# A change to a kernel

A Trainium2 kernel in raw Bass. Each change is traced through the code before it is run; then its result is given, and at the end why.

## The inputs

From the reference program:

~~~python
D_MODEL = 2048
BATCH = 1
SEQ = 256
DEPTH = 2
FFN_HIDDEN = ((8 * D_MODEL + 3 * 256 - 1) // (3 * 256)) * 256
SC_WIDTH = D_MODEL // 2
SC_KERNEL = 3
DN_HEADS = 8
DN_HEAD_DIM = 128
DN_WIDTH = DN_HEADS * DN_HEAD_DIM
DN_CONV = 4
DN_CHUNK = 64
HY_WIDTHS = [SC_WIDTH, SC_WIDTH, SC_WIDTH, 3 * DN_WIDTH, DN_WIDTH, DN_HEADS, DN_HEADS]
HY_COLS = sum(HY_WIDTHS)
NSA_HEADS = 16
NSA_KV_HEADS = 4
NSA_HEAD_DIM = 128
NSA_KV_WIDTH = NSA_KV_HEADS * NSA_HEAD_DIM
CMP_BLOCK = 32
CMP_STRIDE = 16
CMP_HIDDEN = 2 * NSA_HEAD_DIM
SEL_BLOCK = 64
N_SELECT = 16
WINDOW = 512
SEL_Q_BLOCK = 16
WIN_Q_BLOCK = 128
NSA_WIDTHS = [NSA_HEADS * NSA_HEAD_DIM] + [NSA_KV_WIDTH] * 6 + [3 * NSA_HEADS]
NSA_COLS = sum(NSA_WIDTHS)
ATTN_SCALE = NSA_HEAD_DIM ** -0.5
ROPE_THETA = 10000.0
LN_EPS = 1e-5
NORM_EPS = 1e-6
NEG_INF = -1e30
DEEPNORM_ALPHA = (2 * DEPTH) ** 0.25
DEEPNORM_BETA = (8 * DEPTH) ** -0.25
N_EVEN = (DEPTH + 1) // 2
N_ODD = DEPTH // 2
~~~

The reference program's inputs, by name, type and shape:

~~~text
x: float32 [1, 256, 2048]
positions: int32 [1, 256]
ln_mix_g: float32 [2, 2048]
ln_mix_b: float32 [2, 2048]
ln_ffn_g: float32 [2, 2048]
ln_ffn_b: float32 [2, 2048]
ffn_w_in: float32 [2, 2048, 11264]
ffn_w_out: float32 [2, 5632, 2048]
hy_w_in: float32 [1, 2048, 7184]
sc_conv_w: float32 [1, 3, 1024]
dn_conv_w: float32 [1, 4, 3072]
dn_a_log: float32 [1, 8]
dn_dt_bias: float32 [1, 8]
dn_norm_w: float32 [1, 128]
hy_w_out: float32 [1, 2048, 2048]
nsa_w_in: float32 [1, 2048, 5168]
cmp_pos_k: float32 [1, 32, 128]
cmp_w1_k: float32 [1, 4096, 256]
cmp_w2_k: float32 [1, 256, 128]
cmp_pos_v: float32 [1, 32, 128]
cmp_w1_v: float32 [1, 4096, 256]
cmp_w2_v: float32 [1, 256, 128]
nsa_w_out: float32 [1, 2048, 2048]
~~~

## The kernel

This version passes the check below. Parts that the changes do not touch are left out, as marked.

~~~python
from contextlib import ExitStack
import numpy as np
import concourse.bass as bass
from concourse import mybir
F32 = mybir.dt.float32
F32R = mybir.dt.float32r
I32 = mybir.dt.int32
ALU = mybir.AluOpType
ACT = mybir.ActivationFunctionType
AX = mybir.AxisListType
ds = bass.ds
P = 128
D = 2048
KT = D // P
SEQ = 256
NT = SEQ // P
# ... lines 17 to 19 left out
CH = 512
# ... lines 21 to 23 left out
NH, NG = 16, 4
HPG = NH // NG
DH = 128
CMPB, STRIDE = 32, 16
NCMP = SEQ // STRIDE - CMPB // STRIDE + 1
# ... lines 29 to 61 left out
def trunk(nc, x_in, positions, ln_mix_g, ln_mix_b, ln_ffn_g, ln_ffn_b, ffn_w_in, ffn_w_out,
# ... lines 63 to 66 left out
    S, C = plan.slab, plan.chunk
    ctx = ExitStack()
    with ctx:
        def sem(name):
            return ctx.enter_context(nc.semaphore(name))
        place = [16512]
        def sb(name, shape, dt=F32, offset=None):
            size = 4 * int(np.prod(shape[1:]))
            if offset is None:
                offset = place[0]
                place[0] += (size + 31) // 32 * 32
            return nc.alloc_sbuf_tensor_at(name, shape, dt, offset=offset)
# ... lines 79 to 89 left out
        big_at = place[0]
# ... lines 91 to 93 left out
        gb_at = place[0]
        gb = sb("gb", [P, 2, D])
        ident = sb("ident", [P, P])
        ones = sb("ones", [P, P])
# ... lines 98 to 114 left out
        used = 0
        def part(n, shape_str=None, **kw):
            nonlocal used
            v = big[:, used:used + n]
            used += n
            assert used <= 12288
            return v.rearrange(shape_str, **kw) if shape_str else v
# ... lines 122 to 129 left out
        gb_flat = gb[:, :, :].rearrange("p a n -> p (a n)")
# ... lines 131 to 158 left out
        hid = yt_flat[:, 1024:2048].rearrange("p (t n) -> p t n", t=NT)
        used = 0
        qT = part(NH * SEQ, "p (h t) -> p h t", h=NH)
        ksT = part(2 * NG * SEQ, "p (b h t) -> p b h t", b=2, h=NG)
# ... lines 163 to 175 stand in the diff
        rope_a = yt_flat[:, 1024:2048].rearrange("p (t n) -> p t n", t=NT)
        rope_b = yt_flat[:, 2048:3072].rearrange("p (t n) -> p t n", t=NT)
        cosb = yt_flat[:, 3072:3328].rearrange("p (t n) -> p t n", t=NT)
        sinb = yt_flat[:, 3328:3584].rearrange("p (t n) -> p t n", t=NT)
        cosc = yt_flat[:, 3584:3712]
        sinc = yt_flat[:, 3712:3840]
        blk_sum = yt_flat[:, 0:CMPB * NCG].rearrange("p (l r) -> p l r", l=CMPB)
        angle = yt_flat[:, 2048:2240].rearrange("p (a n) -> p a n", a=3)
# ... lines 184 to 194 stand in the diff
        SLOT = 4 * 2048
        spare_at = [big_at + SLOT * k for k in range(6)] + [a_at] + [at_ + SLOT * k for at_ in (yt_at, xt_at, xt_at + 2 * SLOT) for k in range(2)]
        spare_hi = [sb(f"spare_hi{k}", [P, 1024], F32R, offset=v) for k, v in enumerate(spare_at)]
        spare_lo = [sb(f"spare_lo{k}", [P, 1024], F32R, offset=v + SLOT // 2) for k, v in enumerate(spare_at)]
# ... lines 199 to 203 left out
        halves_staged = sem("halves_staged")
        slab_in = [sem(f"slab_in{n}") for n in range(RAW_SLOTS)]
        first_in = [sem(f"first_in{n}") for n in range(RAW_SLOTS)]
        tile_w_in = [sem(f"tile_w_in{k}") for k in range(FINE)]
        tile_hi, tile_lo = sem("tile_hi"), sem("tile_lo")
        w_hi_ready, w_lo_ready = sem("w_hi_ready"), sem("w_lo_ready")
        half_used = sem("half_used")
        a_hi_ready, a_lo_ready = sem("a_hi_ready"), sem("a_lo_ready")
        pair_free = [sem(f"pair_free{n}") for n in range(2)]
        sp_ready = [sem(f"sp_ready{n}") for n in range(4)]
        sp_free = [sem(f"sp_free{n}") for n in range(4)]
        x_in_sem, xt_in, small_in, nsa_in, w2_in = sem("x_in_sem"), [sem(f"xt_in{q}") for q in range(8)], sem("small_in"), sem("nsa_in"), sem("w2_in")
        gb_in, out_done = sem("gb_in"), sem("out_done")
        consts, pool_chain, x_scaled = sem("consts"), sem("pool_chain"), sem("x_scaled")
        dve, act_done = sem("dve"), sem("act_done")
        var_ready, std_ready, nmr_ready, x_normed = sem("var_ready"), sem("std_ready"), sem("nmr_ready"), sem("x_normed")
        xt_hi_ready, xt_lo_ready = sem("xt_hi_ready"), sem("xt_lo_ready")
        stage_free, silu_done = sem("stage_free"), sem("silu_done")
        hT_ready = sem("hT_ready")
        bank_whole, xT_ready, yt_by_act, yt_by_dve = sem("bank_whole"), sem("xT_ready"), sem("yt_by_act"), sem("yt_by_dve")
        ident_ready, out_ready = sem("ident_ready"), sem("out_ready")
        out_by_pool = sem("out_by_pool")
        base_in_ready = sem("base_in_ready")
        gc_row_ready, gc_out, gc_in, beta_out, beta_in = sem("gc_row_ready"), sem("gc_out"), sem("gc_in"), sem("beta_out"), sem("beta_in")
        for_act, for_pe, from_act, gb_free = sem("for_act"), sem("for_pe"), sem("from_act"), sem("gb_free")
# ... lines 229 to 231 left out
        K, n_uses = {}, 0
        def uses(names):
            nonlocal n_uses
            for name in names:
                K[name] = n_uses
                n_uses += 1
# ... lines 238 to 250 left out
        for hh in range(2):
            uses([("ks", hh), ("qs", hh)])
        uses([("o", 0, hh) for hh in range(2)] + [("v", 1, hh) for hh in range(2)] + [("o", 1, hh) for hh in range(2)])
        uses([("y", t, hh) for t in range(NT) for hh in range(2)])
        uses([("gates",), ("kh",), ("kcmp",), ("kcmpT",), ("vh",)] + [("kv", 0, a) for a in range(2)])
        uses([("vcmp",)] + [("kv", 1, a) for a in range(2)])
        def scores_use(g, t):
# ... lines 258 to 280 stand in the diff
            return w_hi[:, h % HL_SLOTS, :].rearrange("p (k n) -> p k n", n=P)
        def softmax_row(t, n):
            return sm[:, (4 + n if t == 0 else 1 + n), :]
        def sp_bank(name):
            return bank[4 + K[name] % 4]
        def wait_sp(eng, name, i=None, per=0):
            eng.wait_ge(sp_ready[K[name] % 4], at(K[name] // 4 + 1, i, per // 4))
# ... lines 288 to 320 left out
        def wait_sp_read(eng, name):
            eng.wait_ge(sp_free[K[name] % 4], K[name] // 4 + 1)
# ... lines 323 to 328 left out
        def hands(names):
            nonlocal n_fp
            for name in names:
                n_fp += 1
                FP[name] = n_fp
        hands([("g",)])
        hands([("base", t, hh) for t, hh in units])
        for n in range(1, len(BLOCKS) - 1):
# ... lines 337 to 346 stand in the diff
            for name in names:
                n_fa += 1
                FA[name] = n_fa
        told([("scores", 0, 0, b) for b in range(3)])
        for g in range(NG):
            told([("scores", g, 1, b) for b in range(3)])
            if g < NG - 1:
                told([("rope", g + 1)] + [("scores", g + 1, 0, b) for b in range(3)])
        def exps_done(g, t, b):
            return 21 + 3 * (2 * g + t) + b + 1
        @block.sync
        def _(sp):
# ... lines 359 to 366 left out
            def small(name, w):
                lo = w.shape[-1] - P
# ... lines 369 to 439 left out
        def _(pool):
# ... lines 441 to 443 left out
            def own(ins):
                count[0] += 1
                ins.then_inc(pool_chain, 1)
                pool.wait_ge(pool_chain, count[0])
# ... lines 448 to 465 left out
            blocks = on_blocks[:, :, :].rearrange("p a (s c) -> p (a s) c", s=2)
# ... lines 467 to 474 left out
            pool.dma_start(norm_w, bcast(dn_norm_w[0], DH)).then_inc(small_in, 16)
# ... lines 476 to 487 left out
            pool.wait_ge(from_act, 1)
# ... lines 489 to 497 left out
            if stop != "l0":
# ... lines 499 to 512 left out
                pool.dma_start(misc_w[:, 0:64], bcast(inv_freq, DH // 2)).then_inc(nsa_in, 16)
# ... lines 514 to 516 left out
            if stop != "l0":
                pool.wait_ge(x_scaled, 2 * NT)
                for b, w in enumerate((cmp_w2_k, cmp_w2_v)):
                    pool.dma_start(w2[:, b, :, :], w[0].rearrange("(k p) n -> p k n", p=P)).then_inc(w2_in, 16)
# ... lines 521 to 527 left out
                pool.tensor_tensor(v, v, gb[:, 1, cols], ALU.add).then_inc(out_by_pool, 1)
# ... lines 529 to 537 left out
        def _(act):
            h_next = [0]
            def halves(count, i=None, per=0):
                for _ in range(count):
                    h = h_next[0]
                    if h >= 2 * total_slabs:
                        return
                    if h < 2 * RAW_SLOTS:
                        act.wait_ge((slab_in if h % 2 else first_in)[h // 2], 16)
                    elif h % 2 == 0:
                        act.wait_ge(slab_in[h // 2 % RAW_SLOTS], at(16 * (h // 2 // RAW_SLOTS + 1), i, 2 * per))
                    if before_in_slot[h] is not None:
                        act.wait_ge(half_used, at(before_in_slot[h] + 1, i, per))
                    if h in all_split:
                        act.wait_ge(a_lo_ready, all_split[h])
                    if h in gates_halves:
                        src = half_of(h).rearrange("p (k n) -> p k n", n=P)[:, :, P - N_GATES:]
                        act.activation(gates_of(h)[:, :, 0:N_GATES], src, ACT.Copy).then_inc(w_hi_ready, 1)
                    else:
                        act.activation(weights_of(h)[0], half_of(h), ACT.Copy).then_inc(w_hi_ready, 1)
                    h_next[0] += 1
# ... lines 559 to 563 left out
                act.wait_ge(half_used, at(chunk_end[c], i, 16 * per))
                return pair(c)
            def early_split(name, kt):
# ... lines 567 to 573 stand in the diff
                    if kt < n - EARLY[name]:
                        early_split(name, EARLY[name] + kt)
                    halves(1)
                for kt in range(EARLY[name], n):
                    halves(2 if kt < n - 2 else n - 1 - kt)
            def outer(name, n):
                src = outer_src(name)
                def split(kt, i=None):
# ... lines 582 to 584 left out
                    act.activation(a_hi[:, kt % 4, :], s_, ACT.Copy).then_inc(a_hi_ready, 1)
# ... lines 586 to 600 left out
            def root(n, t):
                act.wait_ge(var_ready, NT * n + t + 1)
                act.activation(rstd[:, t:t + 1], mv[:, t, 1:2], ACT.Sqrt, bias=eps_ln[:, :]).then_inc(std_ready, 1)
            def normalise(n, t):
                act.wait_ge(nmr_ready, NT * n + t + 1)
                for c in range(2):
                    v = x[:, t, c * D // 2:(c + 1) * D // 2]
                    act.activation(v, v, ACT.Identity, bias=nmr[:, t:t + 1], scale=rstd[:, t:t + 1]).then_inc(x_normed, 1)
            def turned_y(n, t, q):
# ... lines 610 to 612 left out
                for a in range(4):
                    kt = 4 * q + a
                    ins = act.activation(yt[:, kt, tok], src[:, a * P:(a + 1) * P], ACT.Identity,
                                         bias=lnT[:, 1, kt:kt + 1], scale=lnT[:, 0, kt:kt + 1])
                ins.then_inc(yt_by_act, 1)
            def turned_hi(n, t, q):
# ... lines 619 to 623 left out
                act.activation(xt_hi[:, kts, tok], yt[:, kts, tok], ACT.Copy).then_inc(xt_hi_ready, 1)
# ... lines 625 to 646 left out
            def ffn(layer):
                c0 = C[f"ffn{layer}"]
                def gate(c, n, i=None):
                    b = chunk_in(c, i, 2)
                    if n:
                        act.wait_ge(pair_free[(c - 1) % 2], at((c - 1) // 2 + 1, i, 2))
                    for t in range(NT):
                        ins = act.activation(sg[:, t, :], b[t][:, :], ACT.Silu)
                    ins.then_inc(pair_free[c % 2], 1)
# ... lines 656 to 703 left out
            def done(ins):
                n_from[0] += 1
                ins.then_inc(from_act, 1)
# ... lines 707 to 759 left out
            def put(name, dst, n=512):
                wait_sp(act, name)
                act.activation(dst, sp_bank(name)[:, 0:n].rearrange("p (h d) -> p h d", h=4), ACT.Copy)\
                   .then_inc(sp_free[K[name] % 4], 1)
# ... lines 764 to 777 left out
            for n, (t, hh) in enumerate(units):
                halves(1)
                act.wait_ge(for_act, 15 + n)
                for q in range(P // 32):
                    rows = slice(32 * q, 32 * q + 32)
# ... lines 783 to 793 left out
            for n in range(len(BLOCKS)):
# ... lines 795 to 805 left out
                if n < len(BLOCKS) - 1:
                    halves(1)
                    for t, hh in units:
                        name, T = ("tT", t, n, hh), tiles_of(t, hh)[3]
                        if n == len(BLOCKS) - 2:
                            wait_sp(act, name)
                            act.activation(T[0:H, :, 0:H], in_halves(sp_bank(name))[0:H], ACT.Copy).then_inc(sp_free[K[name] % 4], 1)
# ... lines 813 to 817 left out
            def squares(t, hh):
                n_ss = 19 + 2 * t + hh
                act.wait_ge(for_act, n_ss)
# ... lines 821 to 824 left out
                act.wait_ge(from_act, n_from[0])
                done(act.activation(sm[:, 11, 4 * hh:4 * hh + 4], sm[:, 10, 4 * hh:4 * hh + 4], ACT.Sqrt,
                                    bias=eps_nm[:, :], scale=1.0 / DH))
# ... lines 828 to 852 left out
            def rotary_tables():
                act.wait_ge(for_act, 23)
# ... lines 855 to 861 left out
            def keep_values(n, c):
# ... lines 863 to 865 left out
                ins.then_inc(pair_free[c % 2], 1)
# ... lines 867 to 880 left out
            act.activation(gates_out[0:2 * N_GATES], chunk_in(c)[0][0:2 * N_GATES, 0:SEQ], ACT.Copy).then_inc(pair_free[c % 2], 1)
            halves(4)
            wait_sp(act, ("gates",))
            act.activation(gates, sp_bank(("gates",))[:, 0:P].rearrange("p (t n) -> p t n", t=NT)[:, :, 0:N_GATES], ACT.Sigmoid)\
               .then_inc(sp_free[K[("gates",)] % 4], 1)
            def put_hT(name):
                wait_sp(act, name)
                act.activation(cmp_hT[:, :, 0:NCG], sp_bank(name)[:, 0:128].rearrange("p (k n) -> p k n", k=2)[:, :, 0:NCG],
                               ACT.Gelu_apprx_tanh).then_inc(sp_free[K[name] % 4], 1)
            def put_sums(c):
                act.activation(cmp_h[0:2 * NCG], chunk_in(c)[0][0:2 * NCG, 0:CMPH], ACT.Copy).then_inc(pair_free[c % 2], 1)
            def rope_stage(c, n_for):
                b = chunk_in(c)
                act.wait_ge(for_act, n_for)
                for t in range(NT):
                    ins = act.activation(rope_in[:, t, :], b[t][:, :], ACT.Copy)
                ins.then_inc(pair_free[c % 2], 1)
# ... lines 898 to 902 left out
            act.wait_ge(for_pe, FP[("blocks", 1)])
            rope_stage(C["kvk"], 23)
            halves(8)
            put_sums(C["w1v"])
            halves(3)
            wait_sp(act, ("kcmp",))
            put_hT(("vh",))
# ... lines 910 to 988 stand in the diff
            ln(2)
            ffn(1)
            root(3, 0)
            act.wait_ge(nmr_ready, NT * 3 + 1)
            v = x[:, 0, FIRST:]
            act.activation(v, v, ACT.Identity, bias=nmr[:, 0:1], scale=rstd[:, 0:1]).then_inc(x_normed, 1)
            root(3, 1)
        @block.vector
        def _(dv):
            h_next = [0]
            n_own, n_pe, n_act = [0], [0], [0]
            def own(ins, i=None, per=0):
                n_own[0] += 1
                ins.then_inc(dve, 1)
                dv.wait_ge(dve, at(n_own[0], i, per))
            def to_act(ins):
                n_act[0] += 1
                ins.then_inc(for_act, 1)
            marks = [0]
            def mark():
                marks[0] += 1
                return dv.memset(sm[:, 0, marks[0] % 16:marks[0] % 16 + 1], 0.0)
            def to_pe(ins, name):
                n_pe[0] += 1
                assert FP[name] == n_pe[0]
                ins.then_inc(for_pe, 1)
            def halves(count, i=None, per=0):
                for _ in range(count):
                    h = h_next[0]
                    if h >= 2 * total_slabs:
                        return
                    hi, lo = weights_of(h)
                    src = half_of(h)
                    if h in gates_halves:
                        src = src.rearrange("p (k n) -> p k n", n=P)[:, :, P - N_GATES:]
                        hi, lo = (gates_of(h)[:, :, n * N_GATES:(n + 1) * N_GATES] for n in range(2))
                    dv.wait_ge(w_hi_ready, at(h + 1, i, per))
                    dv.tensor_tensor(lo, src, hi.bitcast(F32), ALU.subtract).then_inc(w_lo_ready, 1)
                    h_next[0] += 1
# ... lines 1028 to 1037 left out
            def chunk_staged(c, i=None, per=0):
                dv.wait_ge(pair_free[c % 2], at(c // 2 + 1, i, per))
            def chunk_joined(c, n, dst, i=None, per=0):
# ... lines 1041 to 1043 left out
                ins.then_inc(pair_free[c % 2], 1)
                chunk_staged(c, i, per)
            def bc(ap, n):
                return ap.unsqueeze(1).to_broadcast([ap.shape[0], n, ap.shape[-1]])
            def over(ap, n):
                return ap.unsqueeze(2).to_broadcast([ap.shape[0], ap.shape[1], n])
            def early_split(name, kt):
                dv.wait_ge(a_hi_ready, A0[name] + kt + 1)
                dv.tensor_tensor(xt_lo[:, kt, :], outer_src(name)[:, kt, :], xt_hi[:, kt, :].bitcast(F32), ALU.subtract)\
                  .then_inc(a_lo_ready, 1)
# ... lines 1054 to 1217 left out
            for k in range(FINE):
                cols = slice(k % 2 * CH, (k % 2 + 1) * CH)
                hi, lo = weights_of(k // 2)
# ... lines 1221 to 1334 left out
            def sp_out(ins, name):
                ins.then_inc(sp_free[K[name] % 4], 1)
            def sp4(name):
                return sp_bank(name)[:, :].rearrange("p (h d) -> p h d", h=4)
# ... lines 1339 to 1419 left out
            for hh in range(2):
                _, AT, _, T, _, _ = tiles_of(1, hh)
                wait_sp(dv, ("ks", hh))
                for h in range(4):
                    n = 8 + 4 * hh + h
                    ins = dv.scalar_tensor_tensor(T[:, h, :], sp4(("ks", hh))[:, h, :], nbe[:, n:n + 1], T[:, h, :], ALU.mult, ALU.add)
# ... lines 1426 to 1428 left out
                wait_sp_read(dv, ("ks", hh))
# ... lines 1430 to 1439 left out
            def gated(t, hh):
                AT = tiles_of(t, hh)[1]
                n_from[0] += 2
                dv.wait_ge(from_act, n_from[0])
# ... lines 1444 to 1464 left out
            mark().then_inc(gb_free, 1)
# ... lines 1466 to 1470 left out
                return
            halves(1)
            for j in range(4):
# ... lines 1474 to 1479 stand in the diff
                for a in range(n.start, n.stop):
                    own(dv.tensor_copy(sm[r, 15, a:a + 1], misc_w[r, 64 + a:65 + a].bitcast(I32)))
                    own(dv.tensor_scalar(angle[r, a, :], misc_w[r, 0:64], sm[r, 15, a:a + 1], None, ALU.mult))
                av, tv = angle[r, n, :], turns[r, n, :]
                own(dv.tensor_scalar(tv, av, float(1 / (2 * np.pi)), ROUND, ALU.mult, ALU.add))
                own(dv.tensor_scalar(tv, tv, ROUND, None, ALU.subtract))
# ... lines 1486 to 1494 left out
            def block_sum(b, hf):
                lo = slice(16 * hf, 16 * hf + 16)
# ... lines 1497 to 1503 left out
                to_pe(dv.tensor_tensor(blk[b][:, :, NCG:], blk_sum, blk[b][:, :, 0:NCG].bitcast(F32), ALU.subtract), ("blocks", b))
# ... lines 1505 to 1512 left out
            dv.wait_ge(from_act, 21)
# ... lines 1514 to 1527 left out
            dv.wait_ge(for_pe, FP[("blocks", 1)])
            name = ("kcmp",)
            wait_sp(dv, name)
            kb = sp_bank(name)
            rows_ = slice(0, NCG)
            ra, rb = rope_a[rows_, 0, 0:DH], rope_b[rows_, 0, 0:DH]
            dv.tensor_tensor(ra, kb[rows_, 0:DH], cosc[rows_], ALU.mult)
            dv.tensor_tensor(rb[:, 0:hd], kb[rows_, hd:DH], sinc[rows_, 0:hd], ALU.mult)
# ... lines 1536 to 1541 stand in the diff
                for t in range(NT):
                    v = rope_in[:, t, :].rearrange("p (h d) -> p h d", h=4)
                    va = rope_a[:, t, :].rearrange("p (h d) -> p h d", h=4)
                    vb = rope_b[:, t, :].rearrange("p (h d) -> p h d", h=4)
                    dv.tensor_tensor(va, v, bc(cosb[:, t, :], 4), ALU.mult)
# ... lines 1547 to 1549 left out
                dv.wait_ge(for_act, n_act[0])
                dv.tensor_tensor(rope_a, rope_a, rope_b, ALU.add).then_inc(for_pe, 1)
            def put_T(k, dst):
                for a in range(2):
                    dv.wait_ge(sp_ready[(k + a) % 4], (k + a) // 4 + 1)
# ... lines 1555 to 1560 stand in the diff
                    sp_out(dv.tensor_copy(kcmpT[:, 0:NCG], sp_bank(name)[:, 0:NCG]), name)
                else:
                    put_T(K[("kv", 0, 0)], lambda a: ksT[:, 0, 2 * a:2 * a + 2, :])
                rope(C["kv"] if b else C["kvk"])
# ... lines 1565 to 1568 left out
            def before(g, t):
                return (g, 0) if t else (g - 1, 1)
            def scores(g, t):
                kn = (t + 1) * P
                nmax = softmax_row(t, 0)
# ... lines 1574 to 1579 left out
                for b in range(2):
                    v = sc_buf[t][b][:, 0:HPG * kn].rearrange("p (h n) -> p h n", h=HPG)
                    hp = HPG // (t + 1)
                    for k in range(t + 1):
                        name = ("s", g, t, b, k)
                        wait_sp(dv, name)
                        mask = neg_upper.rearrange("p a n -> p (a n)")[:, SEQ - kn:SEQ]
                        sp_out(dv.scalar_tensor_tensor(v[:, hp * k:hp * k + hp, :], sp_bank(name)[:, :].rearrange("p (h n) -> p h n", h=hp),
                                                       SCALE, bc(mask, hp), ALU.mult, ALU.add), name)
                    for k in range(t + 1):
                        wait_sp_read(dv, ("s", g, t, b, k))
# ... lines 1591 to 1618 stand in the diff
                put_T(K[("q", 2 * g)], lambda a: qT[:, 4 * g + 2 * a:4 * g + 2 * a + 2, :])
# ... lines 1620 to 1662 stand in the diff
            ffn(1)
            last_ln(3)
        @block.tensor
        def _(pe):
            n_pe = [0]
            def sp_use(name, i=None, per=0):
                k = K[name]
                if k >= 4:
                    pe.wait_ge(sp_free[k % 4], at(k // 4, i, per // 4))
                return bank[4 + k % 4]
            def sp_done(ins, name):
                ins.then_inc(sp_ready[K[name] % 4], 1)
            def handed(name):
                pe.wait_ge(for_pe, FP[name])
            def used(ins, h=None):
                ins.then_inc(half_used, 1)
            def passes(dst, l_hi, l_lo, r_hi, r_lo, start, stop, shared=False):
                pe.matmul(dst, l_hi, r_hi, start=start, stop=False, skip_group_check=shared)
                pe.matmul(dst, l_hi, r_lo, start=False, stop=False, skip_group_check=shared)
                return pe.matmul(dst, l_lo, r_hi, start=False, stop=stop, skip_group_check=shared)
            def half_in_wide(s, quad, hf, b, i=None, per=0):
                h = 2 * (s + quad) + hf
                pe.wait_ge(w_lo_ready, at(h + 1, i, 2 * per))
                hi, lo = weights_of(h)
# ... lines 1687 to 1693 left out
            def wide_chunk(s, c, i=None, per=0, m=None):
                if c >= 2:
                    pe.wait_ge(pair_free[c % 2], at(c // 2, i, per // 2))
# ... lines 1697 to 1705 left out
            def half_in_chunk(s, quad, hf, b, by_token, i=None, per=0):
                h = 2 * (s + quad) + hf
                pe.wait_ge(w_lo_ready, at(h + 1, i, 2 * per))
                for kk in range(2):
                    kt = 4 * quad + 2 * hf + kk
                    cols = slice(kk * CH, (kk + 1) * CH)
                    hi, lo = (w[:, cols] for w in weights_of(h))
# ... lines 1713 to 1722 left out
            def first_tile(k, b):
                hi, lo = (w[:, k % 2 * CH:(k % 2 + 1) * CH] for w in weights_of(k // 2))
# ... lines 1725 to 1743 left out
            def chunk(s, c, by_token, i=None, per=0, between=None, m=None, after=None):
                if c >= 2:
                    pe.wait_ge(pair_free[c % 2], at(c // 2, i, per // 2))
# ... lines 1747 to 1751 left out
            def small(s, c):
                if c >= 2:
                    pe.wait_ge(pair_free[c % 2], c // 2)
# ... lines 1755 to 1764 left out
            def both_parts(b, n, stacked, m, r_hi, r_lo, start, stop):
                def hi():
                    return pe.matmul(b[0:2 * m, 0:n], stacked[:, 0:2 * m], r_hi, start=start, stop=stop)
                def lo():
# ... lines 1769 to 1824 left out
            def outer_tile(name, norm, kt, tokens, i=None):
                pe.wait_ge(a_lo_ready, at(A0[name] + kt + 1, i, 4))
                hi, lo = act_tile(name, kt)
# ... lines 1828 to 1837 left out
            def outer_tail(name, norm, n):
                h0 = 2 * (S[name] + n - 2)
                for t in range(NT):
                    v = slice(t * P, (t + 1) * P)
                    outer_tile(name, norm, n - TAIL, [t])
                    for c in range(4):
                        hf, cols = c // 2, slice(c % 2 * CH, (c % 2 + 1) * CH)
                        for k in range(2):
                            kt, h = n - 2 + k, h0 + 2 * k + hf
                            hi, lo = act_tile(name, kt)
# ... lines 1848 to 1932 left out
            def transposes(name, srcs, rows=P):
                b = sp_use(name)
                for h, src in enumerate(srcs):
                    ins = pe.transpose(b[0:rows, h * P:(h + 1) * P], src, ident[:, :])
                sp_done(ins, name)
# ... lines 1938 to 2077 left out
            def hidden_T(name, c):
                pe.wait_ge(pair_free[c % 2], c // 2 + 1)
# ... lines 2080 to 2106 left out
            def compress(b_, after):
                s, c = (S["w1k"], C["w1k"]) if b_ == 0 else (S["w1v"], C["w1v"])
                pe.wait_ge(pair_free[c % 2], c // 2)
# ... lines 2110 to 2139 left out
            def scores(g, t):
# ... lines 2141 to 2149 left out
                kn = (t + 1) * P
                hp = HPG // (t + 1)
                for br in range(2):
                    for k in range(t + 1):
                        name = ("s", g, t, br, k)
                        b = sp_use(name)
# ... lines 2156 to 2190 stand in the diff
            n_q = [8]
            def fill(count):
                for _ in range(count):
                    if n_q[0] < 8 * NG:
                        j, m = divmod(n_q[0], 8)
                        c = C["q"] + j
                        if m == 0:
                            pe.wait_ge(pair_free[c % 2], c // 2)
                        half_in_chunk(S["q"] + 4 * j, m // 2, m % 2, pair(c), True)
                        n_q[0] += 1
                    else:
                        if n_out[0] == 0:
                            for c in (C["q"] + NG - 2, C["q"] + NG - 1):
                                pe.wait_ge(pair_free[c % 2], c // 2 + 1)
                        out_halves(1, 2, "out1")
            n_out[0] = 0
            fill(2)
            queries(0)
            fill(1)
            scores(0, 0)
# ... lines 2211 to 2236 stand in the diff
            ffn(1)
_INS = ['x', 'positions', 'ln_mix_g', 'ln_mix_b', 'ln_ffn_g', 'ln_ffn_b', 'ffn_w_in', 'ffn_w_out',
        'hy_w_in', 'sc_conv_w', 'dn_conv_w', 'dn_a_log', 'dn_dt_bias', 'dn_norm_w', 'hy_w_out',
# ... lines 2240 to 2271 left out
~~~

## The check

Each version is built for the chip and then run in the instruction-level simulator with its race detector on. The run must end, and the outputs must be finite and agree with the reference within bounds. A version can fail by a data race, a semaphore race, a deadlock, NaN or inf, wrong values, a read of memory that it has not written, or a refusal by the build. The simulator fills memory that was never written with NaN and refuses most reads of bytes that still belong to an earlier tile.

## Change 1, to the kernel above

~~~diff
--- before.py
+++ after.py
@@ -163,13 +163,14 @@
         gates_out = ksT[:, 0, 0, :]
         vs = part(2 * NT * 512, "p (b t n) -> p b t n", b=2, t=NT)
         kcT = part(2 * NG * SEQ, "p (b h t) -> p b h t", b=2, h=NG)
+        w2 = part(2 * 2 * DH, "p (b k n) -> p b k n", b=2, k=2)
+        cmp_hT = part(128, "p (k n) -> p k n", k=2)
         kcmpT = part(64)
-        vcmp = part(NG * DH, "p (g d) -> p g d", g=NG)
-        w2 = part(2 * 2 * DH, "p (b k n) -> p b k n", b=2, k=2)
+        assert used == 10944
+        used += NG * DH
         neg_cmp = part(NT * NCMP, "p (t n) -> p t n", t=NT)
         ok_cmp = part(NT * NCMP, "p (t n) -> p t n", t=NT)
         cmp_h = yt_flat[:, 3840:3840 + CMPH]
-        cmp_hT = part(128, "p (k n) -> p k n", k=2)
         neg_upper = part(2 * P, "p (a n) -> p a n", a=2)
         posT = part(2 * CMPB, "p (b l) -> p b l", b=2)
         rope_in = yt_flat[:, 0:1024].rearrange("p (t n) -> p t n", t=NT)
@@ -184,11 +185,24 @@
         turns = yt_flat[:, 2240:2432].rearrange("p (a n) -> p a n", a=3)
         sc_more = sb("sc_more", [P, 2048], offset=a_at)
         sc_buf = [[base[:, 1024 * n:1024 * n + 1024] for n in range(2)] for base in (gb_flat, sc_more)]
-        pT_buf = [gb_flat[:, 2048 + 1024 * n:3072 + 1024 * n].rearrange("p (k m) -> p k m", k=2) for n in range(2)]
         kc_flat = kcT.rearrange("p b h t -> p (b h t)")
-        o_buf = kc_flat[:, 0:512].rearrange("p (h d) -> p h d", h=HPG)
-        sc_cmp = [kc_flat[:, 512 + 64 * t:512 + 64 * t + HPG * NCMP].rearrange("p (h n) -> p h n", h=HPG) for t in range(NT)]
-        pT_cmp = kc_flat[:, 640:1152]
+        sc_cmp = [kc_flat[:, 64 * t:64 * t + HPG * NCMP].rearrange("p (h n) -> p h n", h=HPG) for t in range(NT)]
+        kc_at, w2_end = big_at + 4 * 8192, big_at + 4 * 10240
+        v_split = sb("v_split", [P, 2, 2, NT, DH], F32R, offset=kc_at + 4 * 128)
+        p_cmp = sb("p_cmp", [P, 512], F32R, offset=kc_at + 4 * 1152)
+        v_cmp = sb("v_cmp", [P, NG * DH], F32R, offset=big_at + 4 * 10944)
+        p_far = sb("p_far", [P, 2, 2, 512], F32R, offset=gb_at + 4 * 2048)
+        p_near = [sb(f"p_near{n}", [P, 512], F32R, offset=gb_at + 4 * (512 + 1024 * n)) for n in range(2)]
+        p_tail = sb("p_tail", [P, 2, 512], F32R, offset=w2_end - 4 * 384)
+        p_slots = [(p_far[:, 0, 0, :], p_far[:, 0, 1, :]), (p_far[:, 1, 0, :], p_far[:, 1, 1, :]),
+                   (p_near[0][:, :], p_near[1][:, :]), (p_tail[:, 0, :], p_tail[:, 1, :])]
+        ROW_V, ROW_P, ROW_BOTH = slice(32, 32 + NCMP), slice(64, 64 + NCMP), slice(0, 64 + NCMP)
+        p_scaled, p_hi_ready, p_lo_ready = sem("p_scaled"), sem("p_hi_ready"), sem("p_lo_ready")
+        v_hi_ready, v_lo_ready = sem("v_hi_ready"), sem("v_lo_ready")
+        def unit_no(g, t, b, k=0):
+            return 8 * g + 3 * t + (1 if b is None else 2 + (t + 1) * b + k)
+        def scaled_no(g, t, b):
+            return 3 * (2 * g + t) + (1 if b is None else 2 + b)
         gates = sm[:, 8:14, :].rearrange("p a b -> p (a b)").rearrange("p (t n) -> p t n", t=NT)
         blk_at = (gb_at, big_at)
         blk = [sb(f"blk{b}", [P, CMPB, 2 * NCG], F32R, offset=blk_at[b]) for b in range(2)]
@@ -258,23 +272,18 @@
             uses([("c", g, t)] + [("s", g, t, b, k) for b in range(2) for k in range(t + 1)])
         def probs_use(g, t):
             uses([("cT", g, t)] + [("pT", g, t, b, k) for b in range(2) for k in range(t + 1)])
-        def outputs_use(g, t):
-            uses([("co", g, t)] + [("po", g, t, b) for b in range(2)])
         uses([("q", a) for a in range(2)])
         scores_use(0, 0)
         for g in range(NG):
             scores_use(g, 1)
-            if g:
-                uses([("oT", g - 1, 1)])
             probs_use(g, 0)
-            outputs_use(g, 0)
-            uses([("oT", g, 0)])
+            uses([("ao", g, 0)])
             probs_use(g, 1)
             if g < NG - 1:
                 uses([("q", 2 * g + 2 + a) for a in range(2)])
+            uses([("ao", g, 1)])
+            if g < NG - 1:
                 scores_use(g + 1, 0)
-            outputs_use(g, 1)
-        uses([("oT", NG - 1, 1)])
         N_GATES = 3 * NH
         gates_halves = (2 * S["gates"], 2 * S["gates"] + 1)
         def gates_of(h):
@@ -337,10 +346,7 @@
             hands([("m", t, n, hh) for t, hh in units])
         for name in ("rhs", "on"):
             hands([(name, t, hh) for t in range(NT) for hh in range(2)])
-        hands([("blocks", b) for b in range(2)] + [("keys",)] + [("rope", b) for b in ("ks", "kw", 0)] + [("probs", 0, 0)])
-        for g in range(NG):
-            hands([("heads", g, 0), ("probs", g, 1)] + [("rope", g + 1)] * (g < NG - 1) + [("heads", g, 1)]
-                  + [("probs", g + 1, 0)] * (g < NG - 1))
+        hands([("blocks", b) for b in range(2)] + [("keys",)] + [("rope", b) for b in ("ks", "kw", *range(NG))])
         FA, n_fa = {("rope", 0): 26}, 26
         def told(names):
             nonlocal n_fa
@@ -567,7 +573,7 @@
                 act.wait_ge(half_used, 2 * S[name])
                 if name == "out1":
                     for t in range(NT):
-                        wait_sp_read(act, ("oT", kt // HPG, t))
+                        wait_sp_read(act, ("ao", kt // HPG, t))
                 act.activation(xt_hi[:, kt, :], outer_src(name)[:, kt, :], ACT.Copy).then_inc(a_hi_ready, 1)
             def late_halves(name, n):
                 for kt in range(EARLY[name]):
@@ -910,79 +916,75 @@
             halves(5)
             name = ("vcmp",)
             wait_sp(act, name)
-            act.activation(vcmp[0:NCMP], sp_bank(name)[0:NCMP, :].rearrange("p (g d) -> p g d", g=NG), ACT.Copy)\
-               .then_inc(sp_free[K[name] % 4], 1)
+            for rows in (slice(0, NCMP), ROW_P):
+                ins = act.activation(v_cmp[rows, :], sp_bank(name)[0:NCMP, :], ACT.Copy)
+            ins.then_inc(v_hi_ready, 1)
             rope_stage(C["kv"], 24)
             halves(8)
             keep_values(1, C["kv"] + 1)
-            def exps(g, t):
+            def exps(g, t, parts):
                 kn = (t + 1) * P
                 nmax, sums = softmax_row(t, 0), softmax_row(t, 1)
-                act.wait_ge(for_act, FA[("scores", g, t, 0)])
-                for h in range(HPG):
-                    ins = act.activation(sc_cmp[t][:, h, :], sc_cmp[t][:, h, :], ACT.Exp, bias=nmax[:, h:h + 1],
-                                         accum_out=sums[:, h:h + 1])
-                done(ins)
-                for b in range(2):
-                    act.wait_ge(for_act, FA[("scores", g, t, 1 + b)])
-                    v = sc_buf[t][b][:, 0:HPG * kn].rearrange("p (h n) -> p h n", h=HPG)
+                for n in parts:
+                    act.wait_ge(for_act, FA[("scores", g, t, n)])
+                    v = sc_buf[t][n - 1][:, 0:HPG * kn].rearrange("p (h n) -> p h n", h=HPG) if n else sc_cmp[t]
                     for h in range(HPG):
-                        ins = act.activation(v[:, h, :], v[:, h, :], ACT.Exp, bias=nmax[:, 4 + 4 * b + h:5 + 4 * b + h],
-                                             accum_out=sums[:, 4 + 4 * b + h:5 + 4 * b + h])
+                        ins = act.activation(v[:, h, :], v[:, h, :], ACT.Exp, bias=nmax[:, 4 * n + h:4 * n + h + 1],
+                                             accum_out=sums[:, 4 * n + h:4 * n + h + 1])
                     done(ins)
-            def compressed_T(g, t):
+            def values_hi(g):
+                act.activation(v_split[:, 0, :, :, :], vs[:, :, :, g * DH:(g + 1) * DH], ACT.Copy).then_inc(v_hi_ready, 1)
+            def compressed_hi(g, t):
                 name = ("cT", g, t)
                 wait_sp(act, name)
-                act.activation(pT_cmp[0:NCMP], sp_bank(name)[0:NCMP, :], ACT.Copy).then_inc(sp_free[K[name] % 4], 1)
-            def branches_T(g, t):
-                for b in range(2):
-                    for k in range(t + 1):
-                        name = ("pT", g, t, b, k)
-                        wait_sp(act, name)
-                        act.activation(pT_buf[b][:, k, :], sp_bank(name)[:, :], ACT.Copy).then_inc(sp_free[K[name] % 4], 1)
-            def probs_T(g, t):
-                compressed_T(g, t)
-                branches_T(g, t)
+                for rows in (slice(0, NCMP), ROW_V):
+                    ins = act.activation(p_cmp[rows, :], sp_bank(name)[0:NCMP, :], ACT.Copy)
+                ins.then_inc(p_hi_ready, 1)
+            def branch_hi(g, t, b):
+                for k in range(t + 1):
+                    name = ("pT", g, t, b, k)
+                    wait_sp(act, name)
+                    act.activation(p_slots[2 * b + k][0], sp_bank(name)[:, :], ACT.Copy).then_inc(p_hi_ready, 1)
             def heads_out(g, t):
-                put(("oT", g, t), qT[:, 4 * g:4 * g + 4, t * P:(t + 1) * P])
+                put(("ao", g, t), qT[:, 4 * g:4 * g + 4, t * P:(t + 1) * P])
             halves(8)
             rope_stage(C["q"], 25)
             halves(3)
-            exps(0, 0)
+            c = C["kv"] + 1
+            act.wait_ge(pair_free[c % 2], c // 2 + 1)
+            values_hi(0)
+            exps(0, 0, range(3))
             halves(1)
             for g in range(NG):
                 if g:
-                    exps(g, 1)
-                    halves(1)
                     heads_out(g - 1, 1)
-                    probs_T(g, 0)
-                else:
-                    probs_T(g, 0)
-                    exps(g, 1)
-                    halves(1)
+                    values_hi(g)
+                exps(g, 1, (0, 1))
                 halves(1)
+                compressed_hi(g, 0)
+                for b in range(2):
+                    branch_hi(g, 0, b)
+                exps(g, 1, (2,))
+                halves(2)
+                heads_out(g, 0)
                 if g == NG - 1:
                     for kt in range(8, EARLY["out1"]):
                         early_split("out1", kt)
-                halves(2)
-                if g < NG - 1:
-                    rope_stage(C["q"] + g + 1, FA[("rope", g)])
                 if g == NG - 2:
                     for kt in range(2):
                         early_split("out1", kt)
-                heads_out(g, 0)
-                compressed_T(g, 1)
+                if g < NG - 1:
+                    rope_stage(C["q"] + g + 1, FA[("rope", g)])
+                compressed_hi(g, 1)
+                branch_hi(g, 1, 0)
+                halves(1)
+                branch_hi(g, 1, 1)
                 if g == NG - 2:
-                    for kt in range(2, 4):
+                    for kt in range(2, 8):
                         early_split("out1", kt)
-                halves(1)
-                branches_T(g, 1)
-                if g == NG - 2:
-                    for kt in range(4, 8):
-                        early_split("out1", kt)
-                halves(1)
+                halves(2)
                 if g < NG - 1:
-                    exps(g + 1, 0)
+                    exps(g + 1, 0, range(3))
                 halves(2)
             heads_out(NG - 1, 1)
             late_halves("out1", KT)
@@ -1474,6 +1476,7 @@
                 halves(1)
                 residual(1, j)
             halves(3)
+            own(dv.tensor_scalar(v_cmp[:, :].rearrange("p (a n) -> p a n", a=4), bc(ones[:, :], 4), 0.0, None, ALU.mult))
             dv.wait_ge(nsa_in, 16 * 6)
             rows = [(slice(0, P), slice(0, 2)), (slice(0, NCG), slice(2, 3))]
             for r, n in rows:
@@ -1536,6 +1539,7 @@
             sp_out(dv.tensor_tensor(rb[:, hd:DH], kb[rows_, 0:hd], sinc[rows_, hd:DH], ALU.mult), name)
             wait_sp_read(dv, name)
             to_pe(dv.tensor_tensor(ra, ra, rb, ALU.add), ("keys",))
+            own(dv.tensor_scalar(p_cmp[:, :].rearrange("p (a n) -> p a n", a=4), bc(ones[:, :], 4), 0.0, None, ALU.mult))
             halves(1)
             def rope(c):
                 chunk_staged(c)
@@ -1555,6 +1559,11 @@
                     dv.tensor_copy(dst(a), bank[4 + (k + a) % 4][:, :].rearrange("p (h t) -> p h t", h=2)).then_inc(sp_free[(k + a) % 4], 1)
             for b in range(2):
                 halves(8)
+                if b:
+                    name = ("vcmp",)
+                    dv.wait_ge(v_hi_ready, 1)
+                    dv.tensor_tensor(v_cmp[ROW_V, :], sp_bank(name)[0:NCMP, :], v_cmp[0:NCMP, :].bitcast(F32), ALU.subtract)\
+                      .then_inc(sp_free[K[name] % 4], 1)
                 if b == 0:
                     name = ("kcmpT",)
                     wait_sp(dv, name)
@@ -1591,28 +1600,36 @@
                     to_act(dv.tensor_reduce(nmax[:, 4 + 4 * b:8 + 4 * b], v, AX.X, ALU.max, negate=True))
             def masked(g, t):
                 dv.wait_ge(from_act, exps_done(g, t, 0))
-                dv.tensor_tensor(sc_cmp[t], sc_cmp[t], bc(ok_cmp[:, t, :], HPG), ALU.mult).then_inc(for_pe, 1)
+                own(dv.tensor_tensor(sc_cmp[t], sc_cmp[t], bc(ok_cmp[:, t, :], HPG), ALU.mult))
             def weights(g, t):
                 sums, cf = softmax_row(t, 1), softmax_row(t, 2)
                 dv.wait_ge(from_act, exps_done(g, t, 2))
                 own(dv.reciprocal(cf[:, 0:12], sums[:, 0:12]))
                 own(dv.tensor_tensor(cf[:, 0:12].rearrange("p (b h) -> p b h", b=3), cf[:, 0:12].rearrange("p (b h) -> p b h", b=3),
                                      gate_v[:, t, 4 * g:4 * g + 4, :].rearrange("p h b -> p b h"), ALU.mult))
-            def branches(g, t):
-                if g or t:
-                    wait_sp(dv, ("oT", *before(g, t)))
-                cf = softmax_row(t, 2)
-                for b, name in enumerate((("co", g, t), ("po", g, t, 0), ("po", g, t, 1))):
-                    wait_sp(dv, name)
-                    for h in range(HPG):
-                        w = cf[:, 4 * b + h:4 * b + h + 1]
-                        if b == 0:
-                            ins = dv.tensor_scalar(o_buf[:, h, :], sp4(name)[:, h, :], w, None, ALU.mult)
-                        else:
-                            ins = dv.scalar_tensor_tensor(o_buf[:, h, :], sp4(name)[:, h, :], w, o_buf[:, h, :], ALU.mult, ALU.add)
-                    sp_out(ins, name)
-                    wait_sp_read(dv, name)
-                mark().then_inc(for_pe, 1)
+            def scaled(g, t):
+                kn, cf = (t + 1) * P, softmax_row(t, 2)
+                masked(g, t)
+                weights(g, t)
+                dv.tensor_tensor(sc_cmp[t], sc_cmp[t], over(cf[:, 0:4], NCMP), ALU.mult).then_inc(p_scaled, 1)
+                for b in range(2):
+                    v = sc_buf[t][b][:, 0:HPG * kn].rearrange("p (h n) -> p h n", h=HPG)
+                    dv.tensor_tensor(v, v, over(cf[:, 4 + 4 * b:8 + 4 * b], kn), ALU.mult).then_inc(p_scaled, 1)
+            def values_lo(g):
+                dv.wait_ge(v_hi_ready, g + 2)
+                dv.tensor_tensor(v_split[:, 1, :, :, :], vs[:, :, :, g * DH:(g + 1) * DH], v_split[:, 0, :, :, :].bitcast(F32), ALU.subtract).then_inc(v_lo_ready, 1)
+            def lo_out(ins, name):
+                ins.then_inc(sp_free[K[name] % 4], 1)
+            def compressed_lo(g, t):
+                name = ("cT", g, t)
+                dv.wait_ge(p_hi_ready, unit_no(g, t, None))
+                lo_out(dv.tensor_tensor(p_cmp[ROW_P, :], sp_bank(name)[0:NCMP, :], p_cmp[0:NCMP, :].bitcast(F32), ALU.subtract), name)
+            def branch_lo(g, t, b):
+                for k in range(t + 1):
+                    name = ("pT", g, t, b, k)
+                    hi, lo = p_slots[2 * b + k]
+                    dv.wait_ge(p_hi_ready, unit_no(g, t, b, k))
+                    lo_out(dv.tensor_tensor(lo, sp_bank(name)[:, :], hi.bitcast(F32), ALU.subtract), name)
             halves(8)
             rope(C["q"])
             def turned_q(g):
@@ -1620,43 +1637,40 @@
             halves(3)
             turned_q(0)
             scores(0, 0)
-            masked(0, 0)
-            weights(0, 0)
+            scaled(0, 0)
             halves(1)
             for g in range(NG):
                 scores(g, 1)
-                halves(2 if g else 1)
-                branches(g, 0)
-                if g == 0:
-                    halves(1)
-                masked(g, 1)
-                weights(g, 1)
+                halves(2)
+                values_lo(g)
+                compressed_lo(g, 0)
+                for b in range(2):
+                    branch_lo(g, 0, b)
+                scaled(g, 1)
+                halves(1)
                 if g == NG - 1:
                     for kt in range(8, EARLY["out1"]):
                         early_split("out1", kt)
-                halves(2)
                 if g == NG - 2:
                     for kt in range(2):
                         early_split("out1", kt)
+                halves(2)
+                compressed_lo(g, 1)
                 if g < NG - 1:
                     rope(C["q"] + g + 1)
-                if g == NG - 2:
-                    for kt in range(2, 4):
-                        early_split("out1", kt)
-                halves(1)
-                if g == NG - 2:
-                    for kt in range(4, 8):
-                        early_split("out1", kt)
+                for b in range(2):
+                    branch_lo(g, 1, b)
                 if g < NG - 1:
                     turned_q(g + 1)
+                if g == NG - 2:
+                    for kt in range(2, 8):
+                        early_split("out1", kt)
                 halves(1)
                 if g < NG - 1:
                     scores(g + 1, 0)
-                branches(g, 1)
-                if g < NG - 1:
-                    masked(g + 1, 0)
-                    weights(g + 1, 0)
+                    scaled(g + 1, 0)
                 halves(2)
+            wait_sp(dv, ("ao", NG - 1, 1))
             mark().then_inc(gb_free, 1)
             late_halves("out1", KT)
             ln(2)
@@ -2156,35 +2170,26 @@
                         for h in range(hp):
                             ins = pe.matmul(b[:, h * kn:(h + 1) * kn], qT[:, 4 * g + hp * k + h, v], ksT[:, br, g, 0:kn], start=True, stop=True)
                         sp_done(ins, name)
-            def probs_T(g, t):
+            def compressed_T(g, t):
+                pe.wait_ge(p_scaled, scaled_no(g, t, None))
+                transposes(("cT", g, t), [sc_cmp[t][:, h, :] for h in range(HPG)], NCMP)
+            def branch_T(g, t, b):
                 kn = (t + 1) * P
-                handed(("probs", g, t))
-                transposes(("cT", g, t), [sc_cmp[t][:, h, :] for h in range(HPG)], NCMP)
-                for br in range(2):
-                    pe.wait_ge(from_act, exps_done(g, t, 1 + br))
+                pe.wait_ge(p_scaled, scaled_no(g, t, b))
+                p_ = sc_buf[t][b][:, 0:HPG * kn].rearrange("p (h n) -> p h n", h=HPG)
+                for k in range(t + 1):
+                    transposes(("pT", g, t, b, k), [p_[:, h, k * P:(k + 1) * P] for h in range(HPG)])
+            def outputs(g, t):
+                name = ("ao", g, t)
+                wait_sp_read(pe, ("cT", g, t))
+                b_ = sp_use(name)
+                pe.matmul(b_[:, :], v_cmp[ROW_BOTH, g * DH:(g + 1) * DH], p_cmp[ROW_BOTH, :], start=True, stop=False)
+                pe.wait_ge(v_lo_ready, g + 1)
+                for b in range(2):
                     for k in range(t + 1):
-                        p_ = sc_buf[t][br][:, 0:HPG * kn].rearrange("p (h n) -> p h n", h=HPG)
-                        transposes(("pT", g, t, br, k), [p_[:, h, k * P:(k + 1) * P] for h in range(HPG)])
-            def outputs(g, t):
-                name = ("co", g, t)
-                wait_sp_read(pe, ("cT", g, t))
-                b = sp_use(name)
-                for h in range(HPG):
-                    ins = pe.matmul(b[:, h * P:(h + 1) * P], pT_cmp[0:NCMP, h * P:(h + 1) * P], vcmp[0:NCMP, g, :], start=True, stop=True)
+                        wait_sp_read(pe, ("pT", g, t, b, k))
+                        ins = passes(b_[:, :], v_split[:, 0, b, k, :], v_split[:, 1, b, k, :], *p_slots[2 * b + k], False, b == 1 and k == t)
                 sp_done(ins, name)
-                for br in range(2):
-                    name = ("po", g, t, br)
-                    for k in range(t + 1):
-                        wait_sp_read(pe, ("pT", g, t, br, k))
-                    b = sp_use(name)
-                    for h in range(HPG):
-                        for k in range(t + 1):
-                            ins = pe.matmul(b[:, h * P:(h + 1) * P], pT_buf[br][:, k, h * P:(h + 1) * P],
-                                            vs[:, br, k, g * DH:(g + 1) * DH], start=k == 0, stop=k == t)
-                    sp_done(ins, name)
-            def heads_out(g, t):
-                handed(("heads", g, t))
-                transposes(("oT", g, t), [o_buf[:, h, :] for h in range(HPG)])
             def queries(g):
                 handed(("rope", g))
                 heads_T([("q", 2 * g + a) for a in range(2)])
@@ -2211,26 +2216,25 @@
             fill(1)
             for g in range(NG):
                 scores(g, 1)
-                if g:
-                    heads_out(g - 1, 1)
                 fill(1)
-                probs_T(g, 0)
+                compressed_T(g, 0)
+                for b in range(2):
+                    branch_T(g, 0, b)
                 fill(1)
                 outputs(g, 0)
                 fill(2)
-                heads_out(g, 0)
-                probs_T(g, 1)
+                compressed_T(g, 1)
+                branch_T(g, 1, 0)
+                fill(1)
+                branch_T(g, 1, 1)
                 fill(1)
                 if g < NG - 1:
                     queries(g + 1)
-                fill(1)
+                outputs(g, 1)
                 if g < NG - 1:
                     scores(g + 1, 0)
-                outputs(g, 1)
-                fill(2 if g < NG - 1 else 1)
-            heads_out(NG - 1, 1)
-            fill(1)
-            for name in (("co", NG - 1, 1), ("po", NG - 1, 1, 0), ("po", NG - 1, 1, 1), ("oT", NG - 1, 1)):
+                fill(2)
+            for name in (("pT", NG - 1, 1, 0, 1), ("pT", NG - 1, 1, 1, 0), ("pT", NG - 1, 1, 1, 1), ("ao", NG - 1, 1)):
                 wait_sp_read(pe, name)
             out_halves(EARLY["out1"], 2, "out1")
             late_outer("out1", KT, 2)
~~~

### Trace

1. The diff, hunk by hunk.
 - Layout: `w2` and `cmp_hT` move ahead of `kcmpT`; `used += NG * DH` reserves the hole for `v_cmp`.
 - New tiles: `v_split`, `p_cmp`, `p_far`, `p_near`, `p_tail`; five semaphores; `unit_no`, `scaled_no`.
 - `K`: `co`, `po`, `oT` go, one `ao` per (g,t) comes. `FP`: the `probs` and `heads` hands go.
 - ScalarE: hi copies into F32R tiles. VectorE: zero fills, `scaled`, lo subtractions.
 - TensorE: `outputs` becomes one accumulation group in one bank, with transposed output.

2. Layout sums. `qT` 16·256 = 4096; `ksT` 2·4·256 = 2048, to 6144; `vs` 2·2·512 = 2048, to 8192; `kcT` 2048, to 10240. That agrees with `kc_at = big_at + 4 * 8192`. `w2` takes 512, to 10752; `cmp_hT` 128, to 10880; `kcmpT` 64, to 10944. The assert holds. `v_cmp` takes 512, to 11456. NCMP = 16 − 2 + 1 = 15, so `neg_cmp` and `ok_cmp` take 30 each, to 11516; `neg_upper` 256, to 11772; `posT` 64, to 11836, below 12288. The total is unchanged.

3. Aliases inside `kcT`. `sc_cmp` occupies 0..60 and 64..124. `v_split` is 2·2·2·128 = 1024 words, 128..1152; `p_cmp` is 1152..1664. `w2_end` is `big_at + 4 * 10240`, so `p_tail` starts at word 9856 and has 1024 words, to 10880: the last 384 words of `kcT`, then `w2` and `cmp_hT`. In `kcT` words this is 1664..2048, directly after `p_cmp`. It stops exactly at `kcmpT`, so nothing overlaps there. Does a writer of `p_tail` meet a late reader of `w2` or `cmp_hT`? The first use of slot 3 is `("pT", 0, 1, 1, 1)`, far behind the `vcmp` product on TensorE, which ran before later transposes whose `sp_ready` ScalarE awaits. That closes.

4. Aliases in `gb`. `sc_buf[0]` is gb words 0..1024 and 1024..2048; t=0 uses 4·128 = 512 of each. `p_near[n]` sits at 512+1024n, for 512 words: the unused upper halves. `p_far` fills 2048..4096. `sc_more` holds t=1. Slot index `2*b+k`: t=0 uses slots 0 and 2, t=1 uses all. So slot 2 at t=0 writes gb 512..1024 and 1536..2048, disjoint from the t=0 scores. Fine. `blk0` lies at `gb_at` and has 32·2·NCG words; its last readers are the compress products, long before.

5. Is `p_cmp` zeroed over live data? The fill comes in VectorE after `("keys",)`. `kcT` words 1152..1664 may still hold something: the printed lines give no other use of `kcT` at this stage, but `blk[1]` is at `big_at` with NCG·64 words; with NCG = 60 (4·15), 3840 words, or 4096 with 64. Both end before 8192. `v_cmp`'s fill, at 10944, comes after layer 0; ordinary chunk users of `big` earlier are unprinted. The old layout put part of `w2` there, a DMA destination issued after `x_scaled` reached 2·NT; the new `w2` is at 10240..10752, previously `kcmpT`, `vcmp` and `w2`'s first part. That DMA waits only on `x_scaled`. Who uses big words 10240..10752 in layer 0 after that? Old `w2` was 10240+64+512 = 10816..11328. Layer 0's parts are left out, so the safety of the shift cannot be read.

6. ScalarE fills `v_cmp` from the `vcmp` bank: rows 0..15 and 64..79 hi; VectorE writes rows 32..47 lo, after `v_hi_ready` ≥ 1. `p_cmp`: rows 0..15 and 32..47 hi, 64..79 lo. The product over rows 0..79 is v_hi·p_hi + v_lo·p_hi + v_hi·p_lo, with zeros between. `ROW_BOTH` is 0..79, base partition 0. Start partitions 32 and 64 are quadrant starts. VectorE `tensor_tensor(v_cmp[ROW_V], bank[0:15], v_cmp[0:15])` has one PSUM and one SBUF input, so the two-SBUF quadrant rule does not apply. The zero fill writes F32R from `ones` times 0.0; its semaphore wait is on VectorE. ScalarE then writes `v_cmp` after `sp_ready` of `vcmp`, which depends on VectorE's later hands (`blocks`). `p_cmp` first ScalarE write waits on `cT`, behind `p_scaled`. Both ordered.

7. Bank release. For `vcmp`, ScalarE no longer increments `sp_free`; VectorE does, once. `cT` and `pT` release once, by `lo_out`. `ao` releases once, by `put`. Each use has one increment, so `K//4` counts hold. ScalarE reads the bank before VectorE by `p_hi_ready`, so no PSUM bank is shared in time. The two ScalarE writes use one increment on the last; ScalarE's queue is strict FIFO.

8. Numbers. `unit_no`: per g, t=0 has 1+2 = 3 units, t=1 has 1+4 = 5, total 8. t=1, b=1, k=1: 3+2+2+1 = 8. ScalarE order agrees. `scaled_no` 3 per (g,t), order (0,0),(0,1),(1,0): agrees with VectorE. `v_hi_ready`: 1 for `vcmp`, then g+2: agrees.

9. Reuse hazards. `values_hi(g)` overwrites `v_split` after `heads_out(g-1, 1)`, which awaited `ao` (g−1,1): TensorE had finished. `p_cmp` for (g,1) is written after `heads_out(g,0)`; for (g+1,0) after `heads_out(g,1)`. `p_slots` likewise; VectorE lo writes follow `p_hi_ready`. Slot 2 against t=0 scores: none. Slots `p_near` at t=1 against scores(g+1,0): disjoint halves. `sc_buf[t]` rewritten by `scores(g,1)` before (g−1,1) transposes end? VectorE has awaited `p_hi_ready` of those transposes by `branch_lo`, so they are read. `sc_cmp` the same.

10. `K` order against TensorE order: c/s(g,1), cT/pT(g,0), ao(g,0), cT/pT(g,1), q, ao(g,1), scores(g+1,0). TensorE prints just that order. Deadlock question: for use k, `sp_use` awaits k−4. `ao(g,0)` awaits `pT(g,1)`... no: the preceding four of `ao(g,0)` are s(g,1,1,1), cT, pT, pT, all freed by VectorE. VectorE `compressed_lo(g,0)` awaits ScalarE `compressed_hi`, which follows `exps(g,1,(0,1))`, fed by `scores(g,1)`: done earlier. `scaled(g,1)` awaits exps part 2, issued after `branch_hi(g,0)`. Fine.
 (g,1): cT, four pT, q, q. The first q awaits pT(0,0)'s successor, k−4, i.e. pT(b0,k0). TensorE `queries` awaits VectorE `rope`, done after `compressed_lo(g,1)` and before `branch_lo(g,1)`. But `branch_T(g,1,1)`, k=1, is the fifth use, needing cT freed: `compressed_lo` precedes the rope. k=0 needs `ao(g,0)`, freed by `heads_out`. `rope` awaits `chunk_staged` from `rope_stage`, before `compressed_hi(g,1)` on ScalarE, while VectorE's `compressed_lo` precedes `rope`; `rope_stage` awaits `for_act` ≥ FA[("rope", g)], whose increments precede. No cycle.

11. `FA` order: scores(g,1) then rope(g+1) then scores(g+1,0). `told` emits `rope` once per g. `exps_done` order g,t,b: ScalarE emits (0,0)0–2, (g,1)0,1, then 2. Agrees. The `halves` counts: ScalarE trip 1+2+1+2+2 = 8; VectorE 2+1+2+1+2 = 8; TensorE fills 1+1+2+1+1+2 = 8, against initial fills 2+1+1 = 4. Old TensorE trip: 1+1+2+1+1+2 = 8, last 1+1+2+1+1+1 and a final 1 = 8. New last trip: 8. The fills total 4+24+8 = 36; the old total was 4+24+8 = 36. `n_q` runs 8 to 32 over 24 fills, so `out_halves` formerly ran 12 calls, now 12. The tail then calls `out_halves(EARLY["out1"], 2, "out1")` itself, whose definition is left out.

12. `for_pe` counts: `rope()` increments `for_pe` directly at the old lines, six trips, and `hands` keeps `ks`, `kw`, 0..3. `masked` now uses `own`; `mark().then_inc(for_pe)` is gone. Agrees.

13. Partition coverage of the PSUM group: one `start=True` over all 512 columns, then accumulation; output is d × (h, token), which `put` copies to `qT`. F32R operands: v_hi, v_lo, p_hi, p_lo are produced as F32R. `over(cf, NCMP)` shapes [P,4,15] agree. A VectorE `tensor_tensor` on v with a broadcast has both inputs full-partition, quadrant 0. The scaled probabilities, weighted by gate over sum, give the former sum. `cf` is written under `own`. `qT` overwrite by `heads_out(g,t)`: scores(g,t) had read it, through ScalarE's awaited chain.

14. `wait_sp_read` in late `early_split` for `ao` (kt//4, t): kt 0..7 at g = 2 need `ao(1,1)`, free earlier; values are stored by ScalarE itself. At g = 3, kt 8.. need `ao(2,1)`, already put. The xt_hi wide rows are unprinted-layout, unmoved. `gb_free` now follows a wait for `ao(3,1)`, after which no TensorE read of `p_far` remains.

15. Forecast: no printed line yields a fault. The riskiest accesses are `w2` moved under an early DMA, guarded by `pool.wait_ge(x_scaled, 2 * NT)`, and `p_tail` over `w2` and `cmp_hT`, closed by the `sp_ready` wait in `branch_hi`. A pass is the likelier result, with a race at the moved `w2` the main residue.

Verdict before the run: it passes the check (chance of passing: 70 in 100).

### Result

The version deadlocked.

~~~text
DeadlockException: Deadlock detected!
simulate(): machine quiescent with 51 timeline(s) still parked — deadlock:
  core 0 I-1014: parked on SemWait { wait: SyncWait { sync_type: semaphore, id: 179, ant_name: Some("gb_free"), wait_mode: sem_ge_imm, wait_value: Some(3), wait_reg: None }, receive_overhead_ns: 8 }
  core 0 I-12740: parked on SemWait { wait: SyncWait { sync_type: semaphore, id: 133, ant_name: Some("sp_free2"), wait_mode: sem_ge_imm, wait_value: Some(26), wait_reg: None }, receive_overhead_ns: 29 }
~~~

## Why change 1 failed

Another version passed the same check. Against the failing version:

~~~diff
--- before.py
+++ after.py
@@ -1654,12 +1654,13 @@
                 if g == NG - 2:
                     for kt in range(2):
                         early_split("out1", kt)
-                halves(2)
+                halves(1)
                 compressed_lo(g, 1)
                 if g < NG - 1:
                     rope(C["q"] + g + 1)
-                for b in range(2):
-                    branch_lo(g, 1, b)
+                branch_lo(g, 1, 0)
+                halves(1)
+                branch_lo(g, 1, 1)
                 if g < NG - 1:
                     turned_q(g + 1)
                 if g == NG - 2:
~~~

Counting `halves` from the start of trip g, and taking the two engines level there, VectorE's `halves(2)`, `halves(1)`, `halves(2)` reach the fifth before `compressed_lo(g, 1)`. Each waits on `w_hi_ready`. ScalarE makes its fourth after `branch_hi(g, 1, 0)` and its fifth only after `branch_hi(g, 1, 1)`.

That copy needs `("pT", g, 1, 1, 1)`, four uses after `("cT", g, 1)`: cT, then four pT. `sp_use` therefore holds TensorE until cT is released, and only `compressed_lo(g, 1)` releases it, through `lo_out`. VectorE waits for ScalarE, ScalarE for TensorE, TensorE for VectorE.

The parked `sp_free2` ≥ 26 is likely this `sp_use`; `K`'s base is not printed. `gb_free` ≥ 3 is likely a consequence, since the mark after the loop is never reached.

Before change 1, ScalarE's own copies released cT and pT, so VectorE was not in that link.

The repair makes the early call `halves(1)`, whose fourth half needs only uses freed by the `lo` steps for t = 0, and puts the fifth after `compressed_lo(g, 1)` and `branch_lo(g, 1, 0)`. This cures the cycle.

The rule comes from the code's waits. The Trainium skill's hang guide lists unsatisfiable semaphore waits as a cause of hangs, so a chip would hang too; not run.

The trace in hindsight. Step 10 ended "No cycle." It followed bank releases and `rope`, and even noted that the fifth use needs cT freed and that `compressed_lo` precedes the rope. It left out `halves(2)` directly ahead of `compressed_lo(g, 1)`, which waits on ScalarE.

Step 11 compared only totals, "1+2+1+2+2 = 8" against "2+1+2+1+2 = 8". Running sums would have shown it: VectorE stands at 5 before `compressed_lo(g, 1)`, while ScalarE reaches 4 between its two `branch_hi(g, 1, …)` calls and 6 after them.

Other slips: step 6's rows are 0..14, 32..46 and 64..78, since NCMP is 15, and the product covers rows 0..78, not 0..79. Step 5 says the new `w2` place held `w2`'s first part; the old `w2` began at 10816, so it held `kcmpT` and part of `vcmp`. The residue that step 15 named, a race at `w2`, is not what the run reported, and that layout is unchanged in the version that passed.

To carry over. When a change moves a PSUM bank's release to another engine, compare running counts, not loop totals, of every producer wait that engine meets before the release, and follow the bank's next use four places on.
